# A change to a kernel

A Trainium2 kernel in raw Bass. Each change is traced through the code before it is run; then its result is given, and at the end why.

## The inputs

From the reference program:

~~~python
D_MODEL = 1024
BATCH = 1
SEQ = 1024
DEPTH = 1
DEC_BATCH = 8
DEC_SEQ = 4
PAST_LEN = 1024
PAGE_SIZE = 128
MLA_HEADS = 8
MLA_NOPE = 64
MLA_ROPE = 32
MLA_V = 64
MLA_Q_LORA = 256
MLA_KV_LORA = 128
MLA_SCALE = (MLA_NOPE + MLA_ROPE) ** -0.5
Q_BLOCK = 128
RET_HEADS = 4
RET_DK = 128
RET_DV = 128
RET_CHUNK = 128
N_EXPERTS = 64
N_GROUPS = 8
TOPK_GROUPS = 4
TOP_K = 6
EXPERT_FF = 256
SHARED_FF = 256
ROUTED_SCALE = 2.5
MOE_BLOCK = 128
ROPE_BASE = 10000.0
LN_EPS = 1e-5
RMS_EPS = 1e-6
DEEPNORM_ALPHA = (2 * DEPTH) ** 0.25
DEEPNORM_BETA = (8 * DEPTH) ** -0.25
IN_SPLITS = (MLA_Q_LORA, MLA_KV_LORA, MLA_ROPE, RET_HEADS * RET_DK, RET_HEADS * RET_DK,
             RET_HEADS * RET_DV, RET_HEADS * RET_DV, D_MODEL, D_MODEL)
IN_WIDTH = sum(IN_SPLITS)
kernel_name = 'hybrid_mla_retention_moe_deepnorm_step'
~~~

The reference program's inputs, by name, type and shape:

~~~text
x_prompt: float32 [1, 1024, 1024]
x_sample: float32 [8, 4, 1024]
cache_ckv: float32 [80, 128, 128]
cache_krope: float32 [80, 128, 32]
state_ret: float32 [8, 4, 128, 128]
page_table: int32 [8, 8]
w_in: float32 [1024, 4512]
q_norm_g: float32 [256]
w_q_up: float32 [256, 768]
kv_norm_g: float32 [128]
w_uk: float32 [128, 512]
w_uv: float32 [128, 512]
ret_gn_g: float32 [512]
w_mla_o: float32 [512, 1024]
w_ret_o: float32 [512, 1024]
w_out: float32 [1024, 1024]
ln1_g: float32 [1024]
ln1_b: float32 [1024]
w_router: float32 [1024, 64]
router_bias: float32 [64]
w_exp_gate: float32 [64, 1024, 256]
w_exp_up: float32 [64, 1024, 256]
w_exp_down: float32 [64, 256, 1024]
w_sh_gate: float32 [1024, 256]
w_sh_up: float32 [1024, 256]
w_sh_down: float32 [256, 1024]
ln2_g: float32 [1024]
ln2_b: float32 [1024]
~~~

## The kernel

This version passes the check below. Parts that the changes do not touch are left out, as marked.

~~~python
from contextlib import ExitStack
import concourse.bass as bass
from concourse import mybir
ALU = mybir.AluOpType
ACT = mybir.ActivationFunctionType
F32 = mybir.dt.float32
F32R = mybir.dt.float32r
I32 = mybir.dt.int32
U32 = mybir.dt.uint32
AX = mybir.AxisListType
P = 128
D = 1024
KD = D // P
NT = 9
TOK = NT * P
IN_W = 4512
GATE_W = 2560
CW = 244
NCHUNK = (IN_W - GATE_W) // CW
XT = 1056
TC = XT // 3
QL, KVL, ROPE, NOPE, VD, HEADS = 256, 128, 32, 64, 64, 8
HALF = ROPE // 2
S = 1024
DB, DQ = 8, 4
# ... lines 26 to 28 left out
LIST = (NE + 1) * TOK
# ... lines 30 to 34 left out
SCALE = (NOPE + ROPE) ** -0.5
QCH = ((0, 512), (512, 512), (1024, 128))
NS = DB * DQ
def groups(i):
    return [i] if i < 4 else [2 * i - 4, 2 * i - 3]
def gw(i, gi):
    done = 4 * (gi - groups(i)[0])
    return P * min(4, i + 1 - done)
def project(nc, passed, x_hi, x_lo, gw_sb, gw_in, gates, rot, rot_in, a_rot, ident, id_in, a_ident, xT, w_in, w_gate, proj):
    with ExitStack() as ctx:
        sb = lambda n, s, d=F32: ctx.enter_context(nc.sbuf_tensor(n, s, d))
        sem = lambda n: ctx.enter_context(nc.semaphore(n))
        gw_hi, gw_lo, gate_ps, gw_rounded, gw_split, g_mm = gates
        H = KD // 2
        x_sb = sb("x_sb", [P, KD, XT])
        warm = sb("warm", [P, 1])
        w_sb = sb("w_sb", [P, 2, KD, CW])
        w_hi = sb("w_hi", [P, 2, KD, CW], F32R)
        w_lo = sb("w_lo", [P, 2, KD, CW], F32R)
        o_sb = sb("o_sb", [P, 2, NT, CW])
        x_rounded = sem("x_rounded")
        x_split = sem("x_split")
        w_rounded = sem("w_rounded")
        w_split = sem("w_split")
        cleared = sem("cleared")
        ps = ctx.enter_context(nc.psum_tensor("ps", [P, 4, 512], F32))
        ps_short = ctx.enter_context(nc.psum_tensor("ps_short", [P, 512], F32))
        HALF_C = CW // 2
        LAST = XT - (NT - 1) * P
        warmed = sem("warmed")
        w_half_in = sem("w_half_in")
        XPARTS = ((0, 1), (1, 3), (3, 5), (5, NT))
        x_in = [sem(f"x_in{i}") for i in range(4)]
        w_in_sem = [sem(f"w_ready{c}") for c in range(2)]
        tile_done = sem("tile_done")
# ... lines 70 to 78 left out
        wv = w_in.rearrange("(k p) n -> p k n", p=P)
        pv = proj.rearrange("(t p) n -> p t n", p=P)
        @block.sync
        def _(sp):
# ... lines 83 to 90 left out
            for q in range(2):
                sp.dma_start(gw_sb[:, q], w_gate[q]).then_inc(gw_in[q], 16)
            sp.dma_start(ident[:], a_ident).then_inc(id_in, 16)
            sp.dma_start(rot[:].rearrange("p s t c -> p (s t c)"), a_rot).then_inc(rot_in, 16)
            with sp.Fori(0, NCHUNK // 2 - 1) as r:
                for c in range(2):
# ... lines 97 to 99 left out
                    sp.sem_inc(passed, 1)
                    sp.wait_ge(w_split, split)
                    sp.sem_inc(passed, 1)
                    sp.wait_ge(short_done, sp.snap(r + 1))
                    sp.sem_inc(passed, 1)
                    sp.dma_start(w_sb[:, c], wv[:, :, bass.ds(src_at, CW)]).then_inc(w_in_sem[c], 16)
                    sp.wait_ge(dve_out, by_dve)
                    sp.sem_inc(passed, 1)
                    sp.wait_ge(act_out, by_act)
                    sp.sem_inc(passed, 1)
                    sp.wait_ge((short_dve, short_act)[c], sp.snap(r * 2 + 4))
                    sp.sem_inc(passed, 1)
# ... lines 112 to 129 left out
        def rows(t):
# ... lines 131 to 178 left out
        def _(dve):
# ... lines 180 to 197 left out
            def body(r, last=False):
                def between(j):
# ... lines 200 to 205 left out
                    elif j in (6, 10) and last:
                        n = (j - 6) // 4
                        dve.wait_ge(gw_rounded, n + 1)
                        v.tensor_tensor(gw_lo[:, n], gw_sb[:, n], gw_hi[:, n].bitcast(F32), ALU.subtract).then_inc(gw_split, 1)
# ... lines 210 to 214 left out
        def _(act):
            s_ = nc.scalar
            def round_weights(c, n_in):
                act.wait_ge(w_in_sem[c], n_in)
                act.sem_inc(passed, 1)
                for h in range(2):
                    s_.copy(w_hi[:, c, h * H:(h + 1) * H], w_sb[:, c, h * H:(h + 1) * H]).then_inc(w_rounded, 1)
            def rounded(t):
# ... lines 223 to 225 left out
                s_.copy(x_hi[:, :, rows(t)], x_sb[:, :, rows(t)]).then_inc(x_rounded, 1)
# ... lines 227 to 229 left out
            s_.copy(warm[:], warm[:]).then_inc(warmed, 1)
            act.wait_ge(w_half_in, 16)
            s_.copy(w_hi[:, 0, 0:H], w_sb[:, 0, 0:H]).then_inc(w_rounded, 1)
            rounded(0)
            act.wait_ge(w_in_sem[0], 16)
            s_.copy(w_hi[:, 0, H:], w_sb[:, 0, H:]).then_inc(w_rounded, 1)
            for t in range(1, NT):
                rounded(t)
            def body(r, last=False):
                def between(j):
                    if j == 3:
                        round_weights(1, r * 16 + 16)
                    elif j == 9:
                        evac_short(act, s_.copy, 1, short_act, r)
                    elif j == 13 and not last:
                        round_weights(0, r * 16 + 32)
                    elif j in (5, 7) and last:
                        n = (j - 5) // 2
                        act.wait_ge(gw_in[n], 16)
                        s_.copy(gw_hi[:, n], gw_sb[:, n]).then_inc(gw_rounded, 1)
                evac(act, s_.copy, 1, free_by_act, act_out, r, between)
            with act.Fori(0, NCHUNK // 2 - 1) as r:
                body(r)
            body(NCHUNK // 2 - 1, last=True)
            s_.activation(warm[:], warm[:], ACT.Sigmoid).then_inc(warmed, 1)
def attention(nc, passed, cq_at, mixT, oT, pages, early, ident, ckv, krp, nxt, a, proj, retT, gateT):
    with ExitStack() as ctx:
        sb = lambda n, s, d=F32: ctx.enter_context(nc.sbuf_tensor("t_" + n, s, d))
        sem = lambda n: nc.alloc_semaphore("t_" + n)
        GS = DB // 2
        qg = sb("qg", [P, 2])
        ckvT = sb("ckvT", [P, XT])
        wuv = sb("wuv", [P, HEADS * VD])
        qT = sb("qT", [P, HEADS, XT])
        kT = sb("kT", [P, HEADS, S])
# ... lines 265 to 267 left out
        krs = sb("krs", [ROPE, NS])
# ... lines 269 to 272 left out
        smask = sb("smask", [P, 2, NS])
# ... lines 274 to 283 left out
        cq = nc.alloc_sbuf_tensor_at("t_cq", [P, NT, QL], F32, offset=cq_at)
        rt = turned_flat[:, NT * (QL + KVL):NT * (QL + KVL) + 4 * TC].rearrange("p (a s c) -> p a s c", a=2, s=2)
        pTs = early[:, 0:8 * P].rearrange("p (j n) -> p j n", n=P)
        pTs_new = early[0:NS, 9 * P:10 * P]
        page_both = pages[:, 0:8192].rearrange("p (s j c) -> p s j c", s=GS, j=8)
        page_kvT, page_kv = page_both[:, :, :, 0:P], page_both[:, :, :, P:2 * P]
        page_krT = pages[:, 8192:9216]
        cqT = pages[:, 0:2 * XT].rearrange("p (k t) -> p k t", k=2)
        cos4 = pages[:, 2112:2112 + XT]
        sin4 = pages[:, 3168:3168 + XT]
        w_q = pages[:, 4224:6272].rearrange("p (k b n) -> p k b n", k=2, b=8)
        w_uk = pages[:, 6272:6784]
        wukT = pages[0:NOPE, 6784:7808].rearrange("p (h n) -> p h n", h=HEADS)
        v_all = mixT[:, 0:4, :].rearrange("p k t -> p (k t)")[:, 0:8 * HEADS * VD].rearrange("p (t n) -> p t n", t=8)
# ... lines 298 to 308 stand in the diff
        block = ctx.enter_context(nc.Block())
        pv = proj.rearrange("(t p) n -> p t n", p=P)
        PARTS = ((0, 512), (512, 512), (S, NS))
        CONSTS = 3
# ... lines 313 to 316 left out
        M = len(ITEMS)
# ... lines 318 to 322 left out
        first = [sum(n_groups(j) + ends_half(j) for j in range(m)) for m in range(M + 1)]
        after = lambda m: first[m] + n_groups(m)
# ... lines 325 to 329 left out
        def bank(j):
            return pS[:, j, :] if j < 4 else pT[:, j - 4, :] if j < 6 else pO[:, j - 6, :]
# ... lines 332 to 351 left out
        def _(sp):
            sp.dma_start(w_uk, a["w_uk"]).then_inc(w_kv_in, 16)
            sp.dma_start(wuv[:], a["w_uv"]).then_inc(w_kv_in, 16)
            sp.dma_start(qg[:], a["q_norm_gT"]).then_inc(const_in, 16)
            sp.dma_start(w_q.rearrange("p k b n -> p (k b n)"), a["w_q_ext"]).then_inc(w_in_s, 16)
            sp.dma_start(cos4, a["rope_q"][0]).then_inc(w_in_s, 16)
            sp.dma_start(sin4, a["rope_q"][1]).then_inc(w_in_s, 16)
            sp.dma_start(wukT, a["w_ukT_h"].rearrange("h p n -> p h n")).then_inc(w_in_s, 16)
            sp.dma_start(mask[:], a["causal"]).then_inc(const_in, 16)
            sp.dma_start(smask[:], a["causal_s"]).then_inc(const_in, 16)
# ... lines 362 to 371 left out
            def load_pages(g):
                for s in range(GS):
                    for j in range(8):
                        n = (g * GS + s) * 8 + j
                        one = page_of(g, s, j)
                        if n == 0:
                            sp.wait_ge(r_mul, 12)
                            sp.sem_inc(passed, 1)
                            sp.wait_ge(n_ok, 24)
                            sp.sem_inc(passed, 1)
                            sp.wait_ge(ql_mm, 1)
                            sp.sem_inc(passed, 1)
                        if g and s == 0 and j == 0:
                            sp.wait_ge(s_done, at_s[0] + 1)
                            sp.sem_inc(passed, 1)
                            sp.wait_ge(sv_done, 1)
                            sp.sem_inc(passed, 1)
# ... lines 389 to 393 left out
            r_raw, w_raw, sg, r_in, w_in, sg_in = nxt
            sp.wait_ge(s_done, at_s[1] + 1)
            sp.wait_ge(sv_done, 2)
            for j in range(2):
                sp.dma_start(w_raw[:, j], a["w_mix"][j]).then_inc(w_in[j], 16)
            for k in range(4):
                sp.dma_start(r_raw[:, k], retT[k * P:(k + 1) * P, :]).then_inc(r_in, 16)
            for s in range(2):
                sp.dma_start(sg[:, s], gateT[D * s:D * s + P, :]).then_inc(sg_in, 16)
        @block.gpsimd
        def _(pool):
# ... lines 405 to 407 left out
            pool.wait_ge(krT_ok, 2)
            g.tensor_copy(kT[64:96, 1:HEADS, :], kT[64:96, 0:1, :].broadcast_to([32, HEADS - 1, S])).then_inc(kr_spread, 1)
            pool.wait_ge(kr_spread, 1)
# ... lines 411 to 423 left out
                g.tensor_copy(rb[:], rinv[:, 2 * p:2 * p + 2, 4 * c:4 * c + 4].rearrange("p r j -> p j r").unsqueeze(3).broadcast_to([P, 4, 2, VD])).then_inc(rb_ok, 1)
        @block.vector
        def _(dve):
            v = nc.vector
# ... lines 428 to 437 stand in the diff
                dve.wait_ge(r_ok, 4 * max(x - 1, 0))
                if x == 0:
# ... lines 440 to 446 stand in the diff
                dve.wait_ge(r_mul, 2 * x + 2)
                for j in range(4):
                    part = slice(32 * j, 32 * j + 32)
                    v.tensor_tensor(qT[64:96, 4 * r + j, at], rt[part, x % 2, 0], rt[part, x % 2, 1], ALU.add).then_inc(r_ok, 1)
# ... lines 451 to 455 left out
            def sample_queries():
                dve.wait_ge(r_ok, 24)
                v.tensor_copy(qrs[:], qT[64:96, :, S:XT].rearrange("p h (b q) -> p b h q", b=DB)).then_inc(qrs_ok, 1)
                dve.wait_ge(ql_mm, 1)
                v.tensor_copy(qlat[:], bank(55 % 8)[:, 0:HEADS * NS].rearrange("p (h b q) -> p b h q", h=HEADS, b=DB)).then_inc(ql_ok, 1)
            def slot(m, n):
                return pS[:, 2 * (m % 2):2 * (m % 2) + 2, :].rearrange("p a b -> p (a b)")[:, 0:n]
            def softmax_max(m):
                dve.wait_ge(s_done, m + 1)
                if is_s(m):
                    g = ITEMS[m][1]
                    col = lambda i: st_s[:, g, i:i + 1]
                    v.tensor_tensor(s_new[:], pO[:, 1, 256:256 + NS], smask[:, g, :], ALU.add).then_inc(smax, 1)
# ... lines 469 to 484 left out
            def evac_dve(m):
                for g in range(n_groups(m)):
                    if not by_act[first[m] + g]:
                        dve.wait_ge(pt_done, first[m] + g + 1)
# ... lines 489 to 493 left out
            def normalise(m):
# ... lines 495 to 497 left out
                v.tensor_tensor(oT[:, p, 512 * c:512 * (c + 1)], pO[:, c, :], rec[:], ALU.mult).then_inc(o_ok, 1)
# ... lines 499 to 504 left out
            def sample_out(g):
                dve.wait_ge(sv_done, g + 1)
                dve.wait_ge(ssum, 2 * g + 2)
                v.tensor_scalar(olat_n[:], pO[:, 1, 0:KVL], st_s[:, g, 6:7], None, ALU.mult).then_inc(on_ok, 1)
            dve.wait_ge(const_in, 16 * CONSTS)
# ... lines 510 to 529 left out
            normalise(M - 1)
            dve.wait_ge(os_done, 1)
            for r in range(2):
                v.tensor_copy(oT[VD * r:VD * (r + 1), :, S:XT], pO[0:64, 0, 0:HEADS * NS].rearrange("p (k r n) -> p k r n", r=2, n=NS)[:, :, r, :]).then_inc(os_ok, 1)
        @block.scalar
# ... lines 535 to 564 stand in the diff
                act.wait_ge(max_done, m + 1)
                if m >= 2:
                    act.wait_ge(pt_done, after(m - 2))
                if is_s(m):
                    g = ITEMS[m][1]
# ... lines 570 to 577 left out
            def evac_act(m):
                for g in range(n_groups(m)):
                    if by_act[first[m] + g]:
                        act.wait_ge(pt_done, first[m] + g + 1)
                        s_.copy(turned_at(m, g), turned_from(m, g)).then_inc(pt_act, 1)
            def spread(m):
                act.wait_ge(pt_done, after(m) + 1)
                act.wait_ge(o_ok, ends.index(m))
                s_.copy(rec[:], pT[:, after(m) % 2, :]).then_inc(pt_act, 1)
            def sample_turned(g):
                act.wait_ge(ot_done, g + 1)
                s_.copy(olat[:, :, GS * g:GS * (g + 1), :].rearrange("p h b q -> p b h q"),
                        pO[:, 1, 384:512].rearrange("p (b h q) -> p b h q", b=GS, h=HEADS)).then_inc(ot_ok, 1)
# ... lines 591 to 602 left out
        def _(pe):
            t_ = nc.tensor
            def turn(u, src, rows, part, done):
                lo = 4 * part
                for t in range(lo, min(lo + 4, NT)):
# ... lines 608 to 632 stand in the diff
            pe.wait_ge(w_in_s, 64)
            for c in range(3):
                at = slice(c * TC, (c + 1) * TC)
                for x in range(8):
                    if c:
                        if x < 4:
                            pe.wait_ge(n_ok, 8 * (c - 1) + 2 * x + 2)
# ... lines 640 to 646 stand in the diff
                mm = t_.matmul(bank(55 % 8)[:, h * NS:(h + 1) * NS], wukT[:, h, :], qT[0:64, h, S:XT], start=True, stop=True)
            mm.then_inc(ql_mm, 1)
            pe.wait_ge(r_mul, 12)
            pe.wait_ge(r_ok, 8)
            pe.wait_ge(kr_spread, 1)
            def scores(m):
# ... lines 653 to 670 left out
                pe.wait_ge(r_ok, 8 * (((i + 1) * P - 1) // TC + 1))
# ... lines 672 to 727 left out
            def sample_turn(g):
                pe.wait_ge(on_ok, g + 1)
                t_.transpose(pO[:, 1, 384:512], olat_n[:], ident[:]).then_inc(ot_done, 1)
# ... lines 731 to 743 left out
                        sample_turn(g)
            values(M - 1)
            spread(M - 1)
            pe.wait_ge(o_ok, len(ends) - 1)
            for h in range(HEADS):
                mm = t_.matmul(pO[0:64, 0, h * NS:(h + 1) * NS], wuv[:, h * VD:(h + 1) * VD], olat[:, h].rearrange("p b q -> p (b q)"), start=True, stop=True)
            mm.then_inc(os_done, 1)
def retention(nc, passed, x_hi, x_lo, gw_sb, gw_in, first, rot, rot_in, ident, id_in, ckv, krp, a, proj, retT, gateT, out_ret_p, out_ret_s, out_ckv_p, out_ckv_s, out_kr_p, out_kr_s):
    with ExitStack() as ctx:
        sb = lambda n, s, d=F32: ctx.enter_context(nc.sbuf_tensor("r_" + n, s, d))
        sem = lambda n: nc.alloc_semaphore("r_" + n)
        HR = 4
        cq_at = nc.sbuf_base
        raw_qk = sb("raw_qk", [P, 2, NT, P])
        raw_q, raw_k = raw_qk[:, 0], raw_qk[:, 1]
        cq = raw_qk[:].rearrange("p a t c -> p (a t c)").rearrange("p (t c) -> p t c", t=NT)
# ... lines 760 to 765 left out
        dmask_s = sb("dmask_s", [NS, NS])
# ... lines 767 to 778 left out
        qT = sb("qT", [P, TOK])
        kT = sb("kT", [P, TOK])
        qd = sb("qd", [P, TOK])
        attT = sb("attT", [P, 8, P])
        attT_s = sb("attT_s", [NS, NS])
        state = sb("state", [P, 9, P])
        qd_s = sb("qd_s", [P, DB * (NS + DQ)])
# ... lines 786 to 791 left out
        nbias = sb("nbias", [P, NT])
        on = sb("on", [P, NT, P])
        gng = sb("gng", [P, HR])
        gw_hi, gw_lo, gate_ps, gw_rounded, gw_split, g_mm = first
        g_out = sb("g_out", [P, 2, XT])
        srg = sb("srg", [P, 2, XT])
        rT = sb("rT", [P, XT])
        ps = [ctx.enter_context(nc.psum_tensor(f"r_ps{i}", [P, 512], F32)) for i in range(6)] + gate_ps
        g_stored = [sem(f"g_stored{c}") for c in range(2)]
        rq_in, rk_in, rv_in, head_in, pl, dv, q_rot, k_rot, k_dec, turned, ev, qd_ok, att_mm, att_ok, kv_mm, kv_ok, o_mm, \
            os_mm, qs_ok, var_ok, rstd_ok, nb_ok, norm_ok, state_out, sto_ok, g_ev, sig_ok, srg_ok, \
            r_turned, r_ev, r_out, gng_in, lat_in, lat_dv, lat_var, lat_rstd, ckv_ok, kr_ok, lat_out, cq_in, cq_dv, cq_var, cq_rstd = [sem(n) for n in (
                "rq_in rk_in rv_in head_in pl dv q_rot k_rot k_dec turned ev qd_ok att_mm att_ok kv_mm kv_ok o_mm "
                "os_mm qs_ok var_ok rstd_ok nb_ok norm_ok state_out sto_ok g_ev sig_ok srg_ok "
                "r_turned r_ev r_out gng_in lat_in lat_dv lat_var lat_rstd ckv_ok kr_ok lat_out cq_in cq_dv cq_var cq_rstd").split()]
        block = ctx.enter_context(nc.Block())
        pv = proj.rearrange("(t p) n -> p t n", p=P)
        R0 = QL + KVL + ROPE
        CH = 5
        UNITS = 3 * CH
        NCH = HR * CH
        @block.sync
        def _(sp):
# ... lines 815 to 820 left out
            def gate_weights(n):
                sp.wait_ge(gw_rounded, n - 1)
                sp.wait_ge(gw_split, n - 1)
                sp.dma_start(gw_sb[:, n % 2], a["w_gate"][n]).then_inc(gw_in[n % 2], 16)
# ... lines 825 to 832 left out
            def stores(h):
                sp.wait_ge(kv_ok, 8 * h + 8)
                sp.wait_ge(sto_ok, h + 1)
                sp.dma_start(out_ret_p[h], state[:, 8, :]).then_inc(state_out, 16)
                sp.dma_start(out_ret_s[:, h].rearrange("b d v -> d b v"), st_out[:]).then_inc(state_out, 16)
            def turned_out(h):
                sp.wait_ge(r_ev, 3 * h + 3)
                sp.dma_start(retT[h * P:(h + 1) * P, :], rT[:]).then_inc(r_out, 16)
            for h in range(HR):
                for i in range(2, CH):
# ... lines 843 to 846 left out
                    if h == 0 and i == 3:
                        sp.dma_start(gng[:], a["ret_gn_gT"]).then_inc(gng_in, 16)
                        sp.dma_start(ckv, pv[:, :, QL:QL + KVL]).then_inc(lat_in, 16)
# ... lines 850 to 852 left out
                    if i == 3 and h == HR - 1:
                        sp.wait_ge(q_rot, 6 * HR)
                        sp.wait_ge(k_rot, 6 * HR)
# ... lines 856 to 920 left out
        def _(dve):
# ... lines 922 to 983 left out
            for h in range(HR):
# ... lines 985 to 1036 left out
                for n in range(NT):
                    rows = P if n < 8 else NS
# ... lines 1039 to 1058 left out
        def _(act):
# ... lines 1060 to 1065 left out
            def unit(h, u):
                i, c = u // 3, u % 3
                at = slice(c * TC, (c + 1) * TC)
                bank = ps[6 + (UNITS * h + u) % 2][:, 0:TC]
# ... lines 1070 to 1082 left out
            for h in range(HR):
# ... lines 1084 to 1089 left out
                for g in range(6):
                    dst, part = (qT, kT)[g // 3], g % 3
# ... lines 1092 to 1108 left out
                for n in range(NT):
                    rows = P if n < 8 else NS
                    src = ps[2 + n // 4][:, (n % 4) * P:(n % 4 + 1) * P] if n < 8 else ps[4][0:NS, P:2 * P]
# ... lines 1112 to 1120 left out
        def _(pe):
# ... lines 1122 to 1128 left out
            def gates(h, lo, hi):
# ... lines 1130 to 1148 left out
            for h in range(HR):
# ... lines 1150 to 1154 left out
                for g in range(6):
                    src, part = (qr, kr)[g // 3], g % 3
# ... lines 1157 to 1174 left out
                def first_keys_values():
                    pe.wait_ge(k_dec, h * 2 + 1)
                    pe.wait_ge(rv_in, 16 * h + 16)
                    pe.wait_ge(kv_ok, h * 8)
# ... lines 1179 to 1182 left out
                pe.wait_ge(r_ev, 3 * h)
# ... lines 1184 to 1188 left out
                t_.matmul(ps[4][0:NS, 0:NS], kT[:, S:S + NS], qT[:, S:S + NS], start=True, stop=True).then_inc(att_mm, 1)
# ... lines 1190 to 1206 left out
                def outputs(g):
                    for n in range(4 * g, 4 * g + 4):
                        if n:
                            pe.wait_ge(kv_ok, h * 8 + n)
                        out = ps[2 + g][:, (n % 4) * P:(n % 4 + 1) * P]
# ... lines 1212 to 1216 left out
                gates(h, 8, 9)
                pe.wait_ge(kv_ok, h * 8 + 4)
                keys_values(1)
                gates(h, 9, 11)
                outputs(1)
                if h < HR - 1:
                    gates(h, 11, UNITS)
# ... lines 1224 to 1229 stand in the diff
        sb = lambda n, s, d=F32: ctx.enter_context(nc.sbuf_tensor("x_" + n, s, d))
        sem = lambda n: nc.alloc_semaphore("x_" + n)
        wo_hi, wo_lo = wo
        wo_raw = oT.rearrange("p k t -> p (k t)")[:, 0:KD * 512].rearrange("p (k n) -> p k n", k=KD)
        oT_hi = sb("oT_hi", [P, 4, XT], F32R)
# ... lines 1235 to 1237 left out
        r_raw, w_raw, sg0, r_in, w_in_s, sg0_in = nxt
# ... lines 1239 to 1241 left out
        t1 = pages[:, 5632 + 2 * XT:5632 + 2 * XT + 2 * TC].rearrange("p (u n) -> p u n", u=2)
        t2 = pages[:, 4224:4224 + 2 * TC].rearrange("p (u n) -> p u n", u=2)
        A = [ctx.enter_context(nc.psum_tensor(f"x_A{i}", [P, 512], F32)) for i in range(3)]
        B = [ctx.enter_context(nc.psum_tensor(f"x_B{i}", [P, 512], F32)) for i in range(3)]
# ... lines 1246 to 1252 left out
        def _(sp):
            def gates(j):
                for s in range(2):
                    sp.dma_start(sg[j % 2][:, s], gateT[D * s + j * P:D * s + (j + 1) * P, :]).then_inc(sg_in[j % 2], 16)
            gates(1)
            def weights(j):
                sp.wait_ge(w_hi_ok, 2 * j - 3)
                sp.wait_ge(w_lo_ok, 2 * j - 3)
                sp.dma_start(w_raw[:, j % 2], a["w_mix"][j]).then_inc(w_in_s[j % 2], 16)
# ... lines 1262 to 1268 left out
            sp.dma_start(pages[:, 0:KD * 512].rearrange("p (k n) -> p k n", k=KD), a["w_out"].rearrange("(k p) n -> p k n", p=P)[:, :, 512:D]).then_inc(wo1_in, 16)
# ... lines 1270 to 1361 left out
        def _(pe):
            t_ = nc.tensor
            def part(out, w0, hi, lo, j, c):
# ... lines 1365 to 1403 left out
def trunk(nc, passed, begun, mixT, ident, early, wo_parts, m_parts, wb, gu_in, ready, pages, wo1_in, w_d, d_in, a, h_rows, base, tok_list, meta):
    with ExitStack() as ctx:
        sb = lambda n, s, d=F32: ctx.enter_context(nc.sbuf_tensor("m_" + n, s, d))
        sem = lambda n: nc.alloc_semaphore("m_" + n)
# ... lines 1408 to 1457 left out
        Y, xT, x_turned, xT_act, xT_dve, e_gu_done = begun
# ... lines 1459 to 1793 left out
        def _(pe):
# ... lines 1795 to 1801 left out
            def out(t, c):
# ... lines 1803 to 1807 left out
                hi, lo = ((wo_hi, wo_lo), (wo1_hi, wo1_lo))[c]
# ... lines 1809 to 1815 left out
            def turn(t):
                n = n_of(t)
                pe.wait_ge(h_ok, t + 1)
                pe.wait_ge(hT_ok, 2 * t)
                for q in range(2):
                    for k in range(4):
                        d = (4 * q + k) * P
                        mm = t_.transpose(T[:, q, k * P:k * P + n], z[0:n, t % 3, d:d + P], ident[0:n, 0:n])
                    mm.then_inc(turned, 1)
# ... lines 1825 to 1911 left out
def experts(nc, passed, begun, acc_in, pages, ident, wb, gu_in, ready, w_d, d_in, early, ln2_in, a, h_rows, tok_list, meta, base):
    with ExitStack() as ctx:
        sb = lambda n, s, d=F32: ctx.enter_context(nc.sbuf_tensor("e_" + n, s, d))
        sem = lambda n: ctx.enter_context(nc.semaphore("e_" + n))
# ... lines 1916 to 1918 left out
        GX, xT, x_turned, xT_act, xT_dve, gu_done = begun
# ... lines 1920 to 1930 left out
        Y = [ctx.enter_context(nc.psum_tensor(f"e_Y{i}", [P, 512], F32)) for i in range(2)]
# ... lines 1932 to 1948 left out
        def _(sp):
# ... lines 1950 to 1961 left out
            with sp.Fori(0, more) as r:
                for s in range(W):
                    first = number(sp, sp.snap(r * W + s), 1, LIST - P)
# ... lines 1965 to 2114 left out
        def _(pe):
            t_ = nc.tensor
            def turn(s, c, n_in, n_free):
                pe.wait_ge(x_in[s], n_in)
                for q in range(2):
                    pe.wait_ge((xT_act, xT_dve)[q], n_free)
                    for k in range(4):
                        mm = t_.transpose(T[q][:, k * P:(k + 1) * P], xg[s][:, (4 * q + k) * P:(4 * q + k + 1) * P], ident[:])
                    mm.then_inc(x_turned, 1)
# ... lines 2124 to 2167 left out
def finish(nc, pages, acc_in, early, ln2_in, out_p, out_s):
    with ExitStack() as ctx:
        sb = lambda n, s, d=F32: ctx.enter_context(nc.sbuf_tensor("c_" + n, s, d))
        sem = lambda n: ctx.enter_context(nc.semaphore("c_" + n))
# ... lines 2172 to 2198 left out
        def _(act):
            s_ = nc.scalar
            def total(t):
                act.wait_ge(acc_in[t], 16)
                act.wait_ge(sum_ok, max(t - 1, 0))
                s_.activation(junk[:, t % 2], acc[:, t, :], ACT.Copy, accum_out=sums[:, t, 0:1]).then_inc(sum_ok, 1)
# ... lines 2205 to 2237 left out
def program(nc, a, o):
    def dram(name, shape, dt=F32):
        return nc.dram_tensor("d_" + name, shape, dt).ap()
    proj = dram("proj", (TOK, IN_W - GATE_W))
    retT = dram("retT", (512, XT))
    gateT = dram("gateT", (2 * D, XT))
    h_rows = dram("h_rows", (TOK + P, D))
    base = dram("base", (TOK + P, D))
    tok_list = dram("tok_list", (LIST, 2))
    meta = dram("meta", (P + 1, 2), I32)
    with nc.semaphore("passed") as passed, ExitStack() as whole:
        gw_in, gu_in, x_in, hb_out, d_in, w_mix_in = [[whole.enter_context(nc.semaphore(f"{n}{s}")) for s in range(c)] for n, c in
                                      (("gw_in", 2), ("gu_in", 4), ("x_in_e", 4), ("hb_out", 3), ("d_in", 4), ("w_mix_in", 2))]
        acc_in = [whole.enter_context(nc.semaphore(f"acc_in{t}")) for t in range(NT)]
        id_in, lists_ok, g_ok, z_out, gw_rounded, gw_split, g_mm, rot_in, r_in, sg0_in, wo1_in, ln2_in, x_turned, xT_act, xT_dve, gu_done = [whole.enter_context(nc.semaphore(n)) for n in "id_in lists_ok g_ok z_out gw_rounded gw_split g_mm rot_in r_in sg0_in wo1_in ln2_in x_turned xT_act xT_dve e_gu_done".split()]
        ident = whole.enter_context(nc.sbuf_tensor("ident", [P, P], F32))
        early = whole.enter_context(nc.sbuf_tensor("early", [P, 2 * D], F32))
        ckv = early[:, 0:NT * KVL].rearrange("p (t c) -> p t c", t=NT)
        krp = early[:, NT * KVL:NT * (KVL + NOPE + ROPE)].rearrange("p (t c) -> p t c", t=NT)
        with (nc.sbuf_tensor("x_hi", [P, KD, XT], F32R) as x_hi, nc.sbuf_tensor("x_lo", [P, KD, XT], F32R) as x_lo,
              nc.sbuf_tensor("gw_sb", [P, 2, KD, P], F32) as gw_sb, nc.sbuf_tensor("gw_hi", [P, 2, KD, P], F32R) as gw_hi,
              nc.sbuf_tensor("gw_lo", [P, 2, KD, P], F32R) as gw_lo, nc.sbuf_tensor("rot", [P, 2, NT, 64], F32) as rot, nc.psum_tensor("gate_ps0", [P, 512], F32) as gate_ps0,
              nc.psum_tensor("gate_ps1", [P, 512], F32) as gate_ps1):
            gates = (gw_hi, gw_lo, [gate_ps0, gate_ps1], gw_rounded, gw_split, g_mm)
            project(nc, passed, x_hi, x_lo, gw_sb, gw_in, gates, rot, rot_in, a["rope64"], ident, id_in, a["ident"], a["xT"], a["w_in"], a["w_gate"], proj)
            with nc.cleanup_on_exit():
                cq_at = retention(nc, passed, x_hi, x_lo, gw_sb, gw_in, gates, rot, rot_in, ident, id_in, ckv, krp, a, proj, retT, gateT, o["ret_p"], o["ret_s"],
                          o["ckv_p"], o["ckv_s"], o["kr_p"], o["kr_s"])
        with nc.sbuf_tensor("mixT", [P, KD, XT], F32) as mixT, ExitStack() as ctx:
            oT = mixT[:, 4:8, :]
            pages = ctx.enter_context(nc.sbuf_tensor("pages", [P, 9216], F32))
            w_d = mixT[:].rearrange("p k t -> p (k t)")[:, 0:8 * D].rearrange("p (s k n) -> p s k n", s=4, k=2)
            nxt = (pages[:, 0:4 * XT].rearrange("p (k t) -> p k t", k=4), early[:].rearrange("p (j k n) -> p j k n", j=2, k=8),
                   pages[:, 5632:5632 + 2 * XT].rearrange("p (s t) -> p s t", s=2), r_in, w_mix_in, sg0_in)
            with nc.cleanup_on_exit():
                attention(nc, passed, cq_at, mixT, oT, pages, early, ident, ckv, krp, nxt, a, proj, retT, gateT)
            wo, wb, m_parts, xg = [], [], [], []
            def halves(c):
                for part in ("hi", "lo"):
                    at = nc.sbuf_base
                    wo.append(ctx.enter_context(nc.sbuf_tensor(f"wo{c}_{part}", [P, KD, 512], F32R)))
                    wb.append(nc.alloc_sbuf_tensor_at(f"wb{len(wb)}", [P, 2, KD, FF], F32, offset=at))
            halves(0)
            with nc.cleanup_on_exit():
                mixing(nc, passed, mixT, oT, pages, nxt, wo, wo1_in, a, gateT, h_rows, base, tok_list)
            halves(1)
            for part in ("hi", "lo"):
                at = nc.sbuf_base
                m_parts.append(ctx.enter_context(nc.sbuf_tensor(f"m_{part}", [P, 2, KD, P], F32R)))
                for q in range(2):
                    xg.append(nc.alloc_sbuf_tensor_at(f"xg{len(xg)}", [P, D], F32, offset=at + 4 * D * q))
            m_parts += [ctx.enter_context(nc.sbuf_tensor(n, [P, 3, D], F32)) for n in ("z_rows", "h_again")]
            lst = ctx.enter_context(nc.sbuf_tensor("lst", [NE, P, 2], F32))
            list_u = ctx.enter_context(nc.sbuf_tensor("list_u", [P, NE + OVER + 4], U32))
            list_w = ctx.enter_context(nc.sbuf_tensor("list_w", [P, NE + OVER + 4], F32))
            g_idx = [ctx.enter_context(nc.sbuf_tensor(f"g_idx{s}", [P, 1], U32)) for s in range(4)]
            ready = (xg, lst, list_u, list_w, g_idx, x_in, lists_ok, g_ok, hb_out, z_out)
            GX = [ctx.enter_context(nc.psum_tensor(n, [P, 2, 512], F32)) for n in ("e_G", "e_T")]
# ... lines 2296 to 2300 left out
def host_arrays(i):
# ... lines 2302 to 2309 left out
    def rows(c, s):
# ... lines 2311 to 2383 left out
~~~

## The check

Each version is built for the chip and then run in the instruction-level simulator with its race detector on. The run must end, and the outputs must be finite and agree with the reference within bounds. A version can fail by a data race, a semaphore race, a deadlock, NaN or inf, wrong values, a read of memory that it has not written, or a refusal by the build. The simulator fills memory that was never written with NaN and refuses most reads of bytes that still belong to an earlier tile.

## Change 1, to the kernel above

~~~diff
--- before.py
+++ after.py
@@ -298,11 +298,11 @@
         pS = ctx.enter_context(nc.psum_tensor("t_S", [P, 4, 512], F32))
         pT = ctx.enter_context(nc.psum_tensor("t_T", [P, 2, 512], F32))
         pO = ctx.enter_context(nc.psum_tensor("t_O", [P, 2, 512], F32))
-        (const_in, ptab_in, w_kv_in, w_in_s, kv_T, kr_T, ckvT_ok, krT_ok, kr_spread,
+        (const_in, ptab_in, w_kv_in, w_in_s, ckvT_ok, krT_ok, kr_spread,
          k_mm, k_act, k_dve, v_mm, v_act, v_dve, cq_T, cqT_ok, n_mm, n_ok, r_mm, r_mul, r_ok, ql_mm, ql_ok, qrs_ok, bd_ok, bd_clear, rinv_ok, rb_ok,
          s_done, masked, max_done, exp_done, pt_done, pt_act, pt_dve, o_done, o_ok, smax, ssum, sv_done, on_ok, ot_done, ot_ok,
          os_done, os_ok, kvT_in) = [sem(n) for n in (
-            "const_in ptab_in w_kv_in w_in kv_T kr_T ckvT_ok krT_ok kr_spread "
+            "const_in ptab_in w_kv_in w_in ckvT_ok krT_ok kr_spread "
             "k_mm k_act k_dve v_mm v_act v_dve cq_T cqT_ok n_mm n_ok r_mm r_mul r_ok ql_mm ql_ok qrs_ok bd_ok bd_clear rinv_ok rb_ok "
             "s_done masked max_done exp_done pt_done pt_act pt_dve o_done o_ok smax ssum sv_done on_ok ot_done ot_ok "
             "os_done os_ok kvT_in").split()]
@@ -428,10 +428,10 @@
             for u in range(8):
                 p, c = u // 2, u % 2
                 dve.wait_ge(k_mm, u + 1)
-                v.tensor_copy(kT[0:64, 2 * p + 1, c * 512:(c + 1) * 512], bank((6 + u) % 8)[64:P]).then_inc(k_dve, 1)
+                v.tensor_copy(kT[0:64, 2 * p + 1, c * 512:(c + 1) * 512], bank(u % 8)[64:P]).then_inc(k_dve, 1)
             for t in range(1, 8, 2):
                 dve.wait_ge(v_mm, t + 1)
-                v.tensor_copy(v_all[:, t, :], bank((14 + t) % 8)).then_inc(v_dve, 1)
+                v.tensor_copy(v_all[:, t, :], bank(t % 8)).then_inc(v_dve, 1)
             def turned_parts(x):
                 c, r = x // 2, x % 2
                 at = slice(c * TC, (c + 1) * TC)
@@ -440,7 +440,7 @@
                     dve.wait_ge(w_in_s, 64)
                 for s, tab in enumerate((cos4, sin4)):
                     dve.wait_ge(r_mm, 2 * x + s + 1)
-                    v.tensor_tensor(rt[:, x % 2, s], bank((28 + 8 * c + 4 + 2 * r + s) % 8)[:, 0:TC], tab[:, at], ALU.mult).then_inc(r_mul, 1)
+                    v.tensor_tensor(rt[:, x % 2, s], bank((30 + 8 * c + 4 + 2 * r + s) % 8)[:, 0:TC], tab[:, at], ALU.mult).then_inc(r_mul, 1)
             def turned_sum(x):
                 c, r = x // 2, x % 2
                 at = slice(c * TC, (c + 1) * TC)
@@ -535,30 +535,28 @@
         def _(act):
             s_ = nc.scalar
             for g, (lo, w) in enumerate(PARTS):
-                act.wait_ge(kv_T, g + 1)
-                s_.copy(ckvT[:, lo:lo + w], bank(g)[:, 0:w]).then_inc(ckvT_ok, 1)
+                s_.copy(ckvT[:, lo:lo + w], bank(2 + g)[:, 0:w]).then_inc(ckvT_ok, 1)
             for g, (lo, w) in enumerate(PARTS):
-                act.wait_ge(kr_T, g + 1)
                 dst = kT[64:96, 0, lo:lo + w] if g < 2 else krs[:]
-                s_.copy(dst, bank(3 + g)[64:96, 0:w]).then_inc(krT_ok, 1)
+                s_.copy(dst, bank(5 + g)[64:96, 0:w]).then_inc(krT_ok, 1)
             for u in range(8):
                 p, c = u // 2, u % 2
                 act.wait_ge(k_mm, u + 1)
-                s_.copy(kT[0:64, 2 * p, c * 512:(c + 1) * 512], bank((6 + u) % 8)[0:64]).then_inc(k_act, 1)
+                s_.copy(kT[0:64, 2 * p, c * 512:(c + 1) * 512], bank(u % 8)[0:64]).then_inc(k_act, 1)
             for t in range(0, 8, 2):
                 act.wait_ge(v_mm, t + 1)
-                s_.copy(v_all[:, t, :], bank((14 + t) % 8)).then_inc(v_act, 1)
+                s_.copy(v_all[:, t, :], bank(t % 8)).then_inc(v_act, 1)
             act.wait_ge(const_in, 16 * CONSTS)
             for u in range(6):
                 arr, (lo, w) = u // 3, PARTS[u % 3]
                 act.wait_ge(cq_T, u + 1)
-                s_.activation(cqT[:, arr, lo:lo + w], bank((22 + u) % 8)[:, 0:w], ACT.Copy, scale=qg[:, arr:arr + 1]).then_inc(cqT_ok, 1)
+                s_.activation(cqT[:, arr, lo:lo + w], bank(u % 8)[:, 0:w], ACT.Copy, scale=qg[:, arr:arr + 1]).then_inc(cqT_ok, 1)
             for c in range(3):
                 at = slice(c * TC, (c + 1) * TC)
                 for p in range(4):
                     act.wait_ge(n_mm, 4 * c + p + 1)
                     for r in range(2):
-                        s_.activation(qT[0:64, 2 * p + r, at], bank((28 + 8 * c + p) % 8)[64 * r:64 * r + 64, 0:TC], ACT.Copy, scale=SCALE).then_inc(n_ok, 1)
+                        s_.activation(qT[0:64, 2 * p + r, at], bank((30 + 8 * c + p) % 8)[64 * r:64 * r + 64, 0:TC], ACT.Copy, scale=SCALE).then_inc(n_ok, 1)
             def slot(m, n):
                 return pS[:, 2 * (m % 2):2 * (m % 2) + 2, :].rearrange("p a b -> p (a b)")[:, 0:n]
             def expo(m):
@@ -608,25 +606,22 @@
                     n = P if t < 8 else NS
                     mm = t_.transpose(bank(u % 8)[0:rows, (t - lo) * P:(t - lo) * P + n], src(t)[0:n], ident[0:n, 0:n])
                 mm.then_inc(done, 1)
-            for g in range(3):
-                turn(g, lambda t: ckv[:, t, :], P, g, kv_T)
-            for g in range(3):
-                turn(3 + g, lambda t: krp[:, t, :], 96, g, kr_T)
             pe.wait_ge(w_kv_in, 32)
-            pe.wait_ge(ckvT_ok, 3)
             for u in range(8):
                 p, c = u // 2, u % 2
+                if u < 3:
+                    pe.wait_ge(ckvT_ok, u + 1)
                 if u >= 5:
                     pe.wait_ge(krT_ok, u - 4 if u < 8 else 3)
-                t_.matmul(bank((6 + u) % 8), w_uk[:, p * P:(p + 1) * P], ckvT[:, c * 512:(c + 1) * 512], start=True, stop=True).then_inc(k_mm, 1)
+                t_.matmul(bank(u % 8), w_uk[:, p * P:(p + 1) * P], ckvT[:, c * 512:(c + 1) * 512], start=True, stop=True).then_inc(k_mm, 1)
             for t in range(8):
                 pe.wait_ge(k_act, t + 1)
                 pe.wait_ge(k_dve, t + 1)
-                t_.matmul(bank((14 + t) % 8), ckvT[:, t * P:(t + 1) * P], wuv[:], start=True, stop=True).then_inc(v_mm, 1)
+                t_.matmul(bank(t % 8), ckvT[:, t * P:(t + 1) * P], wuv[:], start=True, stop=True).then_inc(v_mm, 1)
             for u in range(6):
                 pe.wait_ge(v_act, (u + 2) // 2)
                 pe.wait_ge(v_dve, (u + 1) // 2)
-                turn(22 + u, lambda t: cq[:, t, (u // 3) * P:(u // 3 + 1) * P], P, u % 3, cq_T)
+                turn(24 + u, lambda t: cq[:, t, (u // 3) * P:(u // 3 + 1) * P], P, u % 3, cq_T)
             pe.wait_ge(v_act, 4)
             pe.wait_ge(v_dve, 4)
             pe.wait_ge(cqT_ok, 6)
@@ -640,7 +635,7 @@
                         else:
                             pe.wait_ge(r_mul, 4 * (c - 1) + x - 3)
                     for k in range(2):
-                        mm = t_.matmul(bank((28 + 8 * c + x) % 8)[:, 0:TC], w_q[:, k, x, :], cqT[:, k, at], start=k == 0, stop=k == 1)
+                        mm = t_.matmul(bank((30 + 8 * c + x) % 8)[:, 0:TC], w_q[:, k, x, :], cqT[:, k, at], start=k == 0, stop=k == 1)
                     mm.then_inc(n_mm if x < 4 else r_mm, 1)
             pe.wait_ge(n_ok, 24)
             for h in range(HEADS):
@@ -1224,6 +1219,20 @@
             gates(HR - 1, 11, 13)
             turn_out(HR - 1)
             gates(HR - 1, 13, UNITS)
+            def turned_latents(out, src, rows, part):
+                lo = 4 * part
+                for t in range(lo, min(lo + 4, NT)):
+                    n = P if t < 8 else NS
+                    t_.transpose(out[0:rows, (t - lo) * P:(t - lo) * P + n], src[0:n, t, :], ident[0:n, 0:n])
+            pe.wait_ge(ckv_ok, 1)
+            pe.wait_ge(kr_ok, 2)
+            pe.wait_ge(sto_ok, HR)
+            pe.wait_ge(kv_ok, 8 * HR)
+            pe.wait_ge(r_ev, 3 * HR)
+            for part in range(3):
+                turned_latents(ps[part], ckv, P, part)
+            for part in range(3):
+                turned_latents(ps[3 + part], krp, 96, part)
     return cq_at
 def mixing(nc, passed, mixT, oT, pages, nxt, wo, wo1_in, a, gateT, h_rows, base, tok_list):
     with ExitStack() as ctx:
~~~

### Trace

1. The diff, hunk by hunk.
- Semaphores: `kv_T` and `kr_T` leave both the unpacked tuple and the name string of `attention`.
- DVE: key copies read `bank(u % 8)`, value copies `bank(t % 8)`, and the rotary products use base 30 instead of 28.
- ACT: the latent copies read `bank(2 + g)` and `bank(5 + g)` with no wait. The k, v, cq and q readers get new bank numbers.
- PE in `attention`: six turns are removed, the `ckvT_ok` wait becomes stepwise, and k, v and cq go to banks `u`, `t` and `24 + u`.
- PE q products: base 30.
- PE in `retention`: five waits, then `turned_latents` into `ps[0..2]` (ckv) and `ps[3..5]` (krp), with no increment.

2. Do the banks written in `retention` equal those read in `attention`? `gate_ps0` and `gate_ps1` are allocated before `project` and stay open through `retention`, so they hold banks 0 and 1. The `ps` (4 banks) and `ps_short` (1 bank) of `project` close with its ExitStack. `r_ps0..5` then take banks 2..7, so `ps[i]` is bank 2+i. After `retention` everything closes, and `t_S` takes 0..3, `t_T` 4..5 and `t_O` 6..7. `bank(j)` maps j to physical bank j. ckv part g is written in `ps[g]`, bank 2+g, and read from `bank(2 + g)`. krp part g is written in `ps[3 + g]`, bank 5+g, and read from `bank(5 + g)`. They match for g = 0, 1, 2, giving banks 2,3,4 and 5,6,7.

3. Shapes. Part 0 turns t = 0..3 into columns 0..511, part 1 turns t = 4..7, and part 2 turns t = 8 with n = 32 into columns 0..31. The readers use widths 512, 512 and 32. krp gives 96 output rows and the copy takes rows 64..95, all written. Operands are fp32 SBUF sources and an fp32 identity into fp32 PSUM, the legal output memory for TensorE. `out[0:rows, ...]` starts at partition 0. `ckv`, `krp` and `ident` are parameters of `retention`. Legality closes.

4. Do the new transposes overwrite live data in `ps[0..5]`? `wait_ge(kv_ok, 8 * HR)` is 32, the value that `stores(3)` reaches by `8 * h + 8`. `sto_ok` at 4 equals its `h + 1`. `r_ev` at 12 equals `3 * h + 3` in `turned_out(3)`. The ACT norm reads `ps[2 + n // 4]` and `ps[4][0:NS, P:2 * P]`. Its result `on` feeds `turn_out(HR - 1)`, whose evacuation is what `r_ev` counts, so those reads precede r_ev = 12. The q/k and attention evacuations feed PE products that precede the last outputs. Gate products sit in `ps[6 + ...]`, banks 0 and 1, and are not touched. The bodies that tie each remaining bank to a counter are left out, but all three end-of-life counters are at their last values.

5. Can these waits hang? `ckv_ok` and `kr_ok` descend from the latent load queued at h == 0. The other three are reached by `sp` waits of the same values, and their last producers need only PE work issued earlier, `turn_out(HR - 1)` included. No other engine waits on the new transposes. There is no cycle.

6. Are ckv and krp complete at `ckv_ok` 1 and `kr_ok` 2? Those writers are left out. The names fit one normalisation and two rotary halves, but the total of each, and the writer of the first 64 columns of krp, are not printed. This remains a risk, without a line showing a fault. The buffer `early` is safer than before against reuse: `pTs` is written in `attention`, and the turns now read it a block earlier.

7. Is the PE write ordered before the ACT read? The transposes carry no `then_inc`, and ACT in `attention` reads at once. Issue order alone would not serve: the Trainium skill's PSUM page says a trailing sequencer increment is not completion, while one on a drain is. The end of the `retention` Block stands between them. Its expansion is not printed. The kernel gives evidence of what it orders: `cq` is finished in `retention` through `raw_qk`, whose semaphores are `cq_in cq_dv cq_var cq_rstd`, all local to it. The PE of `attention` turns `cq` through `t_cq` at the same address, waiting only on `v_act` and `v_dve` there. Likewise ckv and krp were read in the old `attention` with no wait for their writers. Thus the Block end already carries compute writes across, and a read under a new tensor name over the same bytes occurs too. That evidence is for SBUF; for PE and PSUM the same boundary is the closing event, and this is the riskiest access.

8. Key products. u=0 waits ckvT_ok 1, reads columns 0..511 (copy 0), and writes bank 0, last used by gates before the boundary. u=1 waits 2, reads 512..1023 and writes bank 1. u=2 waits 3 and writes bank 2, evacuated by copy 0. u=3 and u=4 write banks 3 and 4, evacuated by copies 1 and 2, covered by the 3 already met. u=5, 6, 7 wait krT_ok 1, 2, 3 and write banks 5, 6, 7, exactly those copied by krT g = 0, 1, 2. The readers use `bank(u % 8)`; ACT takes partitions 0..63 and DVE 64..127, different quadrants. No collision.

9. Value products. t=0 waits k_act and k_dve 1 and takes bank 0, t=4 waits 5 for bank 4, and t=7 waits 8 for bank 7. Each bank's key readers are the ones counted. ACT reads even t and DVE odd t at `bank(t % 8)`.

10. cq turns. `turn(24 + u, ...)` gives bank u. u=0 needs v t=0: v_act ≥ 1 is asked. u=1 needs t=1: v_dve ≥ 1. u=4 needs t=4: v_act ≥ 3. u=5 needs t=5: v_dve ≥ 3. ACT reads `bank(u % 8)`. This closes.

11. q products. (30+8c+x)%8 is 6,7,0,1,2,3,4,5 for x=0..7. At c=0, banks 6 and 7 were read by v t=6 (v_act 4) and t=7 (v_dve 4), and banks 0..5 by the cqT copies (cqT_ok 6). All three waits stand before the loop. At c=1, x=0 waits n_ok 2 and x=4 waits r_mul 1; at c=2, x=3 waits n_ok 16 and x=7 waits r_mul 8. The same x keeps the same bank, so the counts hold. ACT uses 30+8c+p and DVE 30+8c+4+2r+s, matching x.

12. Does `bank(55 % 8)`, left at 7, now meet a live bank? In c=2, bank 7 belongs to x=1, an n-type product. `pe.wait_ge(n_ok, 24)` precedes the ql products, so both its ACT reads are done. Before the change it was x=3, also n-type. Had it been x ≥ 4, n_ok would not cover it; it is not. Scores begin only after `r_mul` 12, so the rotary banks 2..5 are free for pS and pT.

13. The removed waits on kv_T and kr_T went with their producers. Tuple and string lose the same two names in the same place, so the unpacking stays aligned. No printed line uses them any more.

14. Weighing: banks, shapes and counts all agree. The riskiest access is ACT's unwaited read of `bank(2 + g)` after the PE transposes in `retention`, closed by that Block's end, which already carries `cq` between the phases. The hidden totals of `ckv_ok` and `kr_ok` are the remaining doubt; if they were above the awaited 1 and 2, a data race could appear. The forecast is that the version passes.

Verdict before the run: it passes the check (chance of passing: 85 in 100).

### Result

The version read memory that it had not written, or went out of bounds.

~~~text
RuntimeError: Attempt to read data for psum tensor t_S (id: 11) accessed memory that's potentially conflicting with
  - r_ps0 (line 794, 
~~~

## Why change 1 failed

Another version passed the same check. Against the failing version (the hunks that bear on the fault; 4 others are left out):

~~~diff
--- before.py
+++ after.py
@@ -295,9 +294,7 @@
         w_uk = pages[:, 6272:6784]
         wukT = pages[0:NOPE, 6784:7808].rearrange("p (h n) -> p h n", h=HEADS)
         v_all = mixT[:, 0:4, :].rearrange("p k t -> p (k t)")[:, 0:8 * HEADS * VD].rearrange("p (t n) -> p t n", t=8)
-        pS = ctx.enter_context(nc.psum_tensor("t_S", [P, 4, 512], F32))
-        pT = ctx.enter_context(nc.psum_tensor("t_T", [P, 2, 512], F32))
-        pO = ctx.enter_context(nc.psum_tensor("t_O", [P, 2, 512], F32))
+        pS, pT, pO = banks[:, 0:4, :], banks[:, 4:6, :], banks[:, 6:8, :]
         (const_in, ptab_in, w_kv_in, w_in_s, ckvT_ok, krT_ok, kr_spread,
          k_mm, k_act, k_dve, v_mm, v_act, v_dve, cq_T, cqT_ok, n_mm, n_ok, r_mm, r_mul, r_ok, ql_mm, ql_ok, qrs_ok, bd_ok, bd_clear, rinv_ok, rb_ok,
          s_done, masked, max_done, exp_done, pt_done, pt_act, pt_dve, o_done, o_ok, smax, ssum, sv_done, on_ok, ot_done, ot_ok,
@@ -791,7 +788,7 @@
         g_out = sb("g_out", [P, 2, XT])
         srg = sb("srg", [P, 2, XT])
         rT = sb("rT", [P, XT])
-        ps = [ctx.enter_context(nc.psum_tensor(f"r_ps{i}", [P, 512], F32)) for i in range(6)] + gate_ps
+        ps = [banks[:, 2 + i, :] for i in range(6)] + gate_ps
         g_stored = [sem(f"g_stored{c}") for c in range(2)]
         rq_in, rk_in, rv_in, head_in, pl, dv, q_rot, k_rot, k_dec, turned, ev, qd_ok, att_mm, att_ok, kv_mm, kv_ok, o_mm, \
             os_mm, qs_ok, var_ok, rstd_ok, nb_ok, norm_ok, state_out, sto_ok, g_ev, sig_ok, srg_ok, \
@@ -2259,18 +2256,19 @@
                                       (("gw_in", 2), ("gu_in", 4), ("x_in_e", 4), ("hb_out", 3), ("d_in", 4), ("w_mix_in", 2))]
         acc_in = [whole.enter_context(nc.semaphore(f"acc_in{t}")) for t in range(NT)]
         id_in, lists_ok, g_ok, z_out, gw_rounded, gw_split, g_mm, rot_in, r_in, sg0_in, wo1_in, ln2_in, x_turned, xT_act, xT_dve, gu_done = [whole.enter_context(nc.semaphore(n)) for n in "id_in lists_ok g_ok z_out gw_rounded gw_split g_mm rot_in r_in sg0_in wo1_in ln2_in x_turned xT_act xT_dve e_gu_done".split()]
+        front = whole.enter_context(ExitStack())
+        banks = front.enter_context(nc.psum_tensor("banks", [P, 8, 512], F32))
         ident = whole.enter_context(nc.sbuf_tensor("ident", [P, P], F32))
         early = whole.enter_context(nc.sbuf_tensor("early", [P, 2 * D], F32))
         ckv = early[:, 0:NT * KVL].rearrange("p (t c) -> p t c", t=NT)
         krp = early[:, NT * KVL:NT * (KVL + NOPE + ROPE)].rearrange("p (t c) -> p t c", t=NT)
         with (nc.sbuf_tensor("x_hi", [P, KD, XT], F32R) as x_hi, nc.sbuf_tensor("x_lo", [P, KD, XT], F32R) as x_lo,
               nc.sbuf_tensor("gw_sb", [P, 2, KD, P], F32) as gw_sb, nc.sbuf_tensor("gw_hi", [P, 2, KD, P], F32R) as gw_hi,
-              nc.sbuf_tensor("gw_lo", [P, 2, KD, P], F32R) as gw_lo, nc.sbuf_tensor("rot", [P, 2, NT, 64], F32) as rot, nc.psum_tensor("gate_ps0", [P, 512], F32) as gate_ps0,
-              nc.psum_tensor("gate_ps1", [P, 512], F32) as gate_ps1):
-            gates = (gw_hi, gw_lo, [gate_ps0, gate_ps1], gw_rounded, gw_split, g_mm)
-            project(nc, passed, x_hi, x_lo, gw_sb, gw_in, gates, rot, rot_in, a["rope64"], ident, id_in, a["ident"], a["xT"], a["w_in"], a["w_gate"], proj)
+              nc.sbuf_tensor("gw_lo", [P, 2, KD, P], F32R) as gw_lo, nc.sbuf_tensor("rot", [P, 2, NT, 64], F32) as rot):
+            gates = (gw_hi, gw_lo, [banks[:, 0, :], banks[:, 1, :]], gw_rounded, gw_split, g_mm)
+            project(nc, passed, banks, x_hi, x_lo, gw_sb, gw_in, gates, rot, rot_in, a["rope64"], ident, id_in, a["ident"], a["xT"], a["w_in"], a["w_gate"], proj)
             with nc.cleanup_on_exit():
-                cq_at = retention(nc, passed, x_hi, x_lo, gw_sb, gw_in, gates, rot, rot_in, ident, id_in, ckv, krp, a, proj, retT, gateT, o["ret_p"], o["ret_s"],
+                cq_at = retention(nc, passed, banks, x_hi, x_lo, gw_sb, gw_in, gates, rot, rot_in, ident, id_in, ckv, krp, a, proj, retT, gateT, o["ret_p"], o["ret_s"],
                           o["ckv_p"], o["ckv_s"], o["kr_p"], o["kr_s"])
         with nc.sbuf_tensor("mixT", [P, KD, XT], F32) as mixT, ExitStack() as ctx:
             oT = mixT[:, 4:8, :]
@@ -2279,7 +2277,8 @@
             nxt = (pages[:, 0:4 * XT].rearrange("p (k t) -> p k t", k=4), early[:].rearrange("p (j k n) -> p j k n", j=2, k=8),
                    pages[:, 5632:5632 + 2 * XT].rearrange("p (s t) -> p s t", s=2), r_in, w_mix_in, sg0_in)
             with nc.cleanup_on_exit():
-                attention(nc, passed, cq_at, mixT, oT, pages, early, ident, ckv, krp, nxt, a, proj, retT, gateT)
+                attention(nc, passed, banks, cq_at, mixT, oT, pages, early, ident, ckv, krp, nxt, a, proj, retT, gateT)
+            front.close()
             wo, wb, m_parts, xg = [], [], [], []
             def halves(c):
                 for part in ("hi", "lo"):
~~~

The message names the pair: a read through `t_S` meets bytes that belong to `r_ps0`. `retention` allocates `r_ps0..5` while `gate_ps0` and `gate_ps1` are open. Its added `turned_latents(ps[part], ckv, P, part)` writes the first transpose into `r_ps0`, bank 2. Those tensors close when `retention` returns, and `attention` allocates a fresh `t_S` over banks 0..3.

ACT's first instruction there, likely the one reported, is `s_.copy(ckvT[:, lo:lo + w], bank(2 + g)[:, 0:w])` at g = 0. It reads `pS[:, 2, :]`, the same bank, before anything has been written through `t_S`. The deciding rule comes from the check's own text: it refuses most reads of bytes that still belong to an earlier tile.

The repair allocates one `banks` tensor and makes `ps` in `retention` and `pS, pT, pO` in `attention` slices of it, with `front.close()` only after `attention`. Banks 2..7 then keep one owner from write to read, which cures the ownership fault. The printed hunks add no wait or increment; four others are left out.

On a chip only the checker's objection seems to apply: both names address bank 2, and the Trainium skill's PSUM page says nothing resets PSUM data within a process. Completion before the read rests on the Block end, whose expansion is not printed (chip not run).

The trace in hindsight. Step 7 went wrong. It singled out the right access, the one step 14 calls "ACT's unwaited read of `bank(2 + g)`", but treated it as a question of ordering. It let "a read under a new tensor name over the same bytes occurs too" settle ownership. That precedent was `t_cq`, placed with `nc.alloc_sbuf_tensor_at(..., offset=cq_at)` in SBUF and read there by PE transposes, not by an ACT copy. The PSUM tensors are fresh `nc.psum_tensor` allocations. The step even noted "That evidence is for SBUF", then carried it over.

Step 2 had already set down the deciding facts: `r_ps0` closes, `t_S` is new, and both cover bank 2. It tested only whether the bank numbers agreed. The check's sentence on earlier tiles, set beside `psum_tensor(f"r_ps{i}", ...)` and `psum_tensor("t_S", ...)`, showed the refusal before the run. Step 14 repeats the error by naming the Block's end as what closes the access.

The bank and semaphore counts of steps 8 to 12 recount correctly.

To carry over. When a change moves a PSUM producer into an earlier phase than its reader, check that both use one live allocation. Matching bank numbers and a phase boundary do not satisfy a checker that tracks which tensor owns the bytes.
